# A change to a kernel

A Trainium2 kernel in raw Bass. Each change is traced through the code before it is run; then its result is given, and at the end why.

## The inputs

From the reference program:

~~~python
D_MODEL = 1024
BATCH = 1
SEQ = 512
DEPTH = 1
DEC_BATCH = 8
DEC_SEQ = 1
PAST_LEN = 2048
PAGE_SIZE = 128
HEAD_DIM = 64
MIX_WIDTH = D_MODEL
SGU_GROUPS = (MIX_WIDTH // 2) // HEAD_DIM
ATT_HEADS = (MIX_WIDTH // 2) // HEAD_DIM
SGU_WIDTH = SGU_GROUPS * HEAD_DIM
ATT_WIDTH = ATT_HEADS * HEAD_DIM
PROJ_COLS = 2 * SGU_WIDTH + 3 * ATT_WIDTH
CHUNK = 128
BLOCK = 128
DILATED_PATTERNS = ((128, 1), (512, 4), (2048, 16))
MAX_WINDOW = 2048
ROPE_THETA = 10000.0
N_EXPERT_GROUPS = 4
EXPERTS_PER_GROUP = 8
N_EXPERTS = N_EXPERT_GROUPS * EXPERTS_PER_GROUP
EXPERT_TOP_K = 2
D_EXPERT = 128
EPS = 1e-6
kernel_name = "hybrid_sgu_dilated_attn_hmoe_step"
_drawn_inputs = setup_inputs
def setup_inputs(seed: int = 0) -> dict:
    key = jax.random.key(seed)
    ks = jax.random.split(key, 20)
    f32 = jnp.float32
    nrm = lambda k, shape, scale: jax.random.normal(k, shape, f32) * scale
    buf = min(MAX_WINDOW, PAST_LEN)
    return {
        "x_prompt": nrm(ks[0], (BATCH, SEQ, D_MODEL), 1.0),
        "x_sample": nrm(ks[1], (DEC_BATCH, DEC_SEQ, D_MODEL), 1.0),
        "cache_win_k": nrm(ks[2], (DEPTH, DEC_BATCH, buf, ATT_HEADS, HEAD_DIM), 1.0),
        "cache_win_v": nrm(ks[3], (DEPTH, DEC_BATCH, buf, ATT_HEADS, HEAD_DIM), 1.0),
        "ln1_g": 1.0 + nrm(ks[4], (DEPTH, D_MODEL), 0.02),
        "w_in": nrm(ks[5], (DEPTH, D_MODEL, PROJ_COLS), D_MODEL ** -0.5),
        "sgu_norm_g": 1.0 + nrm(ks[6], (DEPTH, SGU_GROUPS, HEAD_DIM), 0.02),
        "sgu_w": nrm(ks[7], (DEPTH, SGU_GROUPS, CHUNK, CHUNK), CHUNK ** -0.5),
        "sgu_b": 1.0 + nrm(ks[8], (DEPTH, SGU_GROUPS, CHUNK), 0.02),
        "w_out": nrm(ks[9], (DEPTH, MIX_WIDTH, D_MODEL), MIX_WIDTH ** -0.5),
        "ln2_g": 1.0 + nrm(ks[10], (DEPTH, D_MODEL), 0.02),
        "w_router_group": nrm(ks[11], (DEPTH, D_MODEL, N_EXPERT_GROUPS), D_MODEL ** -0.5),
        "b_router_group": nrm(ks[12], (DEPTH, N_EXPERT_GROUPS), 0.01),
        "w_router_expert": nrm(ks[13], (DEPTH, D_MODEL, N_EXPERTS), D_MODEL ** -0.5),
        "b_router_expert": nrm(ks[14], (DEPTH, N_EXPERTS), 0.01),
        "w_gate": nrm(ks[15], (DEPTH, N_EXPERTS, D_MODEL, D_EXPERT), D_MODEL ** -0.5),
        "w_up": nrm(ks[16], (DEPTH, N_EXPERTS, D_MODEL, D_EXPERT), D_MODEL ** -0.5),
        "w_down": nrm(ks[17], (DEPTH, N_EXPERTS, D_EXPERT, D_MODEL), D_EXPERT ** -0.5),
        "lnf_g": 1.0 + nrm(ks[18], (D_MODEL,), 0.02),
    }
def setup_inputs(seed=0):
    import zlib
    import numpy as np
    out = dict(_drawn_inputs(seed))
    spreads = {}
    factors = {'sgu_norm_g': 2.786, 'ln2_g': 2.704, 'b_router_expert': 5.683, 'lnf_g': 2.908}
    for name, (base, spread) in spreads.items():
        noise = np.random.default_rng([zlib.crc32(name.encode()), seed]).standard_normal(out[name].shape)
        drawn = base * np.exp(spread * noise) if base else spread * noise
        out[name] = __import__('jax').numpy.asarray(drawn.astype(out[name].dtype))
    for name, factor in factors.items():
        out[name] = (out[name] * factor).astype(out[name].dtype)
    return out
~~~

## The kernel

This version passes the check below. Parts that the changes do not touch are left out, as marked.

~~~python
from contextlib import ExitStack
import numpy as np
import concourse.bass as bass
from concourse import mybir
F32 = mybir.dt.float32
I32 = mybir.dt.int32
F16 = mybir.dt.float16
ALU = mybir.AluOpType
ACT = mybir.ActivationFunctionType
AX = mybir.AxisListType.X
P = 128
D = 1024
KD = D // P
SEQ = 512
NS = 8
NT = SEQ // P + 1
HEADS, HD = 8, 64
W = HEADS * HD
# ... lines 19 to 25 left out
PAIRS = NE // 2
ROUNDS = -(-(SEQ + NS) // CAP)
TOTAL = ROUNDS * PAIRS
SLOTS = 7
ROWS = SEQ + NS
# ... lines 31 to 33 left out
H_UP, W_UP = 16.0, 64.0
# ... lines 35 to 43 left out
C_M100 = C_IOTA + TOTAL
# ... lines 45 to 47 left out
C_BIND = C_HM + HEADS
C_BINDT = C_BIND + NS
# ... lines 50 to 59 stand in the diff
        delta = (3 - j) * P + r[:, None] - r[None, :]
        count = ((delta >= 0) & (delta <= P)).astype(int)
        for dil in DILATIONS[1:]:
            count += (delta >= 0) & (delta % dil == 0)
        c[:, C_MASK + j * P:C_MASK + (j + 1) * P] = np.where(
            count > 0, np.log(np.maximum(count, 1)) / SCALE, NEG)
    inv = (np.float32(10000.0) ** (-np.arange(HD // 2, dtype=np.float32) * np.float32(2.0) / np.float32(HD))).astype(np.float32)
# ... lines 67 to 69 left out
        at = C_ROPE + t * HD
# ... lines 71 to 84 left out
    for part in range(2):
# ... lines 86 to 113 left out
TURN_BANK = [n % 2 for n in range(TURNS.index(("sgu", 0)))] + [1] * (NT - 1)
TURN_BANK += [n % 2 for n in range(len(TURNS) - len(TURN_BANK))]
TURN = {u: n for n, u in enumerate(TURNS)}
SPLIT = ("h", "sgu")
# ... lines 118 to 126 stand in the diff
FILL = []
for _t in range(1, NT - 1):
    FILL += [("v", _t, part) for part in range(KD)]
FILL += [("part", "v", 0)] + [("u", 0, part) for part in range(KD)] + [("sum", "v", 0)]
for _t in range(1, NT - 1):
    FILL += [("u", _t, part) for part in range(KD)] + [("pv", _t - 1, 0)]
FILL += [("part", "u", 0)] + [("mix", j, 0) for j in range(4)] + [("sum", "u", 0), ("pv", 3, 0)]
# ... lines 134 to 149 left out
    for kind, t, part in fill_of(n):
# ... lines 151 to 158 left out
def build(nc, x_prompt, x_sample, cache_k, cache_v, ln1_g, w_in, sgu_g, sgu_wt, sgu_w, sgu_bt, sgu_b,
# ... lines 160 to 163 left out
    x2_dram = nc.dram_tensor("tokens_between", (ROWS, D), F32, kind="Internal").ap()
    y2_dram = nc.dram_tensor("expert_rows", (2 * ROWS, D), F32, kind="Internal").ap()
    with ExitStack() as ctx:
        def sb(name, shape, dt=F32):
            return ctx.enter_context(nc.sbuf_tensor(name, shape, dt))
        def sem(name):
            return ctx.enter_context(nc.semaphore(name))
        xflat = sb("x", [P, (NT + 1) * D])
        hflat = sb("tokens_split", [P, KD * (SEQ + NS)])
        wflat = sb("weights_split", [P, 2 * KD * W])
        mid = sb("middle", [P, 4096 + 3072 + KD * P + 512])
        big = sb("big", [P, 4 * 6144])
# ... lines 176 to 179 left out
        iota = sb("iota", [P, TOTAL])
# ... lines 181 to 187 left out
        stat = sb("stat", [P, 72])
        epsc = sb("epsc", [P, 1])
        flag = sb("flag", [P, 1], I32)
        def cut(base, at, *shape):
            n = int(np.prod(shape))
            v = base[:, at:at + n]
            if len(shape) == 2:
                return v.rearrange("p (a b) -> p a b", a=shape[0])
            if len(shape) == 3:
                return v.rearrange("p (a b c) -> p a b c", a=shape[0], b=shape[1])
            return v
# ... lines 199 to 238 left out
        wg = wflat[:, :].bitcast(F16).rearrange("p (s a k n) -> p s a k n", s=2, a=2, k=KD)
        pieces_a = [cut(vring, 1024 * i, 2, W) for i in range(3)] + [cut(mid, 7168, 2, W)]
        pieces_b = [cut(big, 4608 + 1024 * i, 2, W) for i in range(PIECES)]
        def pieces(n):
            return pieces_a if n < 4 else pieces_b
        once = wflat[:, 2048:8192].rearrange("p (m e n) -> p m e n", m=3, e=2)
        sixth = mid[:, 2048:8192].rearrange("p (m e n) -> p m e n", m=3, e=2)
# ... lines 246 to 253 stand in the diff
        pt_sb = cut(att, 2048, 2, 512)
        qb = cut(att, 3072, 2, 512)
        rtmp = cut(att, 0, W)
        vr = cut(vring, 0, 2, NPAT, W)
        h2n = [cut(vring, 0, D), cut(vring, D, D), cut(att, 0, D)]
# ... lines 259 to 262 left out
        gvb = gv[:, 0:W]
# ... lines 264 to 266 left out
        at = [0]
        def route(*shape):
            n = int(np.prod(shape))
            v = cut(att, at[0], *shape)
            at[0] += n
            return v
        onehot_p = route(NT * P).bitcast(F16).rearrange("p (a b) -> p a b", a=2 * NT)
        gates, table = route(2, NT), route(2 * TOTAL)
# ... lines 275 to 280 stand in the diff
        ge = route(NT, NG)
        gpick = route(NT, NG)
        gidx = route(NT)
        lmul = route(NT, NE)
        sel = route(NT, EPG)
        sel2 = route(NT, EPG)
        pickt = route(NT, EPG)
# ... lines 288 to 294 left out
        rm, r1, r2, r3 = [route(2 * NT) for _ in range(4)]
        assert at[0] <= 4096
        gates_tmp = cut(wflat, 1536, 3, 2 * NT)
        slot_no = wflat[:, 1566:1566 + 2 * NT]
        tab = table.bitcast(I32)
        val_q = [cut(gv[:, :].bitcast(F16), 0, 2 * NT, 2, PAIRS),
                 cut(wflat[:, 0:1536].bitcast(F16), 0, 2 * NT, 2, TOTAL - PAIRS)]
# ... lines 302 to 311 stand in the diff
        v_in = [sem(f"v_in{i}") for i in range(2)]
        squares, h_ready = sem("squares"), sem("h_ready")
# ... lines 314 to 327 left out
        sample_part, sample_part_copied, sample_sum, small_in = [
            sem(n) for n in ("sample_part", "sample_part_copied", "sample_sum", "small_in")]
# ... lines 330 to 343 stand in the diff
        gidx_copied, sidx_copied = sem("gidx_copied"), sem("sidx_copied")
        x_landed = [sem(f"x_landed{i}") for i in range(2)]
        y_landed = [sem(f"y_landed{i}") for i in range(2)]
        turned, xt_a, xt_d, gu_done, silu_done, hid_done, hid_turned, hid_copied, down_done, y_a, y_d = [
# ... lines 348 to 356 stand in the diff
        w_out_v = w_out.rearrange("a (k p) n -> (a p) k n", p=P)
        gate_v = [w[0].rearrange("e (p k) f -> p e (k f)", k=KD) for w in (w_gate, w_up)]
# ... lines 359 to 361 left out
        def free_wait(eng, n):
            if n >= 2:
                scalar, count = evacuated(n - 2)
                eng.wait_ge(free_a if scalar else free_d, count)
        def left(eng, unit):
            scalar, count = evacuated(UNIT[unit])
            eng.wait_ge(free_a if scalar else free_d, count)
        def wait_turned_out(eng, unit):
            split, count = turned_out(TURN[unit])
            eng.wait_ge(tp_free_d if split else tp_free_a, count)
        def dram_rows(table, t):
            return table[t * P:t * P + rows_of(t), :]
        def gate_up_load(sp, j, m):
            sp.dma_start(places[j % SLOTS][:, m], gate_v[m][:, 2 * j:2 * j + 2, :]).then_inc(gu_in[j % SLOTS], 16)
        def down_load(sp, j):
# ... lines 377 to 384 stand in the diff
            sp.dma_start(x[:, 0, :], xp[0]).then_inc(x_in[0], 16)
            sp.dma_start(gain[:, :], ln1_g.partition_broadcast(P)).then_inc(gain_in, 16)
            def load_w(n):
# ... lines 388 to 398 left out
                for i, dst in enumerate(pieces(n)):
                    sp.dma_start(dst, src[:, 2 * i:2 * i + 2, :]).then_inc(w_loaded[n // 4][i], 16)
                    if n == 0 and i == 0:
                        sp.dma_start(x[:, 1, :], xp[1]).then_inc(x_in[1], 16)
# ... lines 403 to 412 left out
            def load_q(b):
                sp.dma_start(qb[:, b % 2, :], q_dram[b].partition_broadcast(P)).then_inc(kq_in[b % 2], 16)
# ... lines 415 to 422 left out
            sp.dma_start(x[0:NS, NT - 1, :], xs).then_inc(x_in[NT - 1], 16)
            for t in range(2, NT - 1):
                sp.dma_start(x[:, t, :], xp[t]).then_inc(x_in[t], 16)
            sp.dma_start(cos[:, :, :], const[:, C_ROPE:C_ROPE + NT * HD].rearrange("p (t n) -> p t n", t=NT)).then_inc(rope_in, 16)
            sp.dma_start(sin[:, :, :], const[:, C_ROPE + NT * HD:C_LTRI].rearrange("p (t n) -> p t n", t=NT)).then_inc(rope_in, 16)
            sp.dma_start(small[:, :], const[:, C_M100:C_END]).then_inc(small_in, 16)
# ... lines 429 to 435 stand in the diff
            by_chunk = w_router.rearrange("p k n -> (p k) n").rearrange("(c p) n -> p c n", p=P)
            sp.dma_start(wr[:, :, :], by_chunk).then_inc(consts_in, 16)
            sp.dma_start(gcol[:, :], ln2_g.rearrange("(c p) -> p c", p=P), allow_slow_non_contiguous=True).then_inc(gcol_in, 16)
            sp.dma_start(rbias[:, :], b_router.partition_broadcast(P)).then_inc(consts_in, 16)
            sp.dma_start(bcol[:, :], sgu_bt).then_inc(consts_in, 16)
            sp.dma_start(w00[:, :], sgu_w.partition_broadcast(NS)).then_inc(consts_in, 16)
            sp.dma_start(b0[:, :], sgu_b.partition_broadcast(NS)).then_inc(consts_in, 16)
            sp.wait_ge(q_ready, ENTRY.index(NT - 1) + 1)
# ... lines 444 to 455 left out
            sp.dma_start(wt[:, :, :], sgu_wt).then_inc(wt_in, 16)
# ... lines 457 to 460 left out
                load_v(b)
# ... lines 462 to 467 stand in the diff
            sp.wait_ge(prods, NS)
# ... lines 469 to 489 left out
            def store_x(t):
                left(sp, ("out", 2 * t + 1))
                sp.dma_start(dram_rows(x2_dram, t), x[0:rows_of(t), t, :]).then_inc(x_stored, 16)
# ... lines 493 to 497 left out
            sp.wait_ge(x_stored, 16 * NT)
# ... lines 499 to 504 left out
            for t in range(NT):
                sp.wait_ge(h2w[t], 16)
# ... lines 507 to 520 left out
            def reload_down(j, done):
                sp.wait_ge(down_done, done)
                down_load(sp, j)
            reload_gate_up(SLOTS, 1)
            for j in range(SLOTS, PAIRS):
# ... lines 526 to 550 stand in the diff
            for half in range(2):
                cols_ = slice(half * 512, (half + 1) * 512)
                sp.wait_ge(y_ready, NT + half)
                sp.dma_start(yp[LAST_ORDER[-1]][:, cols_], x_end[:, LAST_ORDER[-1], cols_]).then_inc(y_out, 16)
            sp.wait_ge(y_out, 16 * (NT + 1))
        @block.gpsimd
        def _(pool):
            nc.gpsimd.memset(epsc[:], EPS).then_inc(eps_set, 1)
# ... lines 559 to 561 left out
            for b in range(NS):
# ... lines 563 to 569 left out
                nc.gpsimd.tensor_tensor(
                    prod[:, :, :], kring[:, b % 2],
                    qb[:, b % 2, :].unsqueeze(1).to_broadcast([P, NPAT, W]), ALU.mult).then_inc(prods, 1)
            pool.wait_ge(prods, NS)
            nc.gpsimd.memset(ptm[:, :, :, :], 0.0).then_inc(ptm_zeroed, 1)
            pool.wait_ge(wt_in, 16)
            nc.gpsimd.affine_select(out=wt[:, :, :], in_=wt[:, :, :], compare_op=ALU.is_ge, fill=0.0, base=0,
                                    pattern=[[0, HEADS], [1, P]], channel_multiplier=-1).then_inc(wt_mask, 1)
# ... lines 578 to 588 left out
            for t in range(NT):
                pool.wait_ge(h2w[t], 16)
            pool.wait_ge(tab_ready, 1)
            def gather(n, b, first=False):
                if not first:
                    pool.wait_ge(turned, n - 1)
                index = tab[:, n:n + 1] if isinstance(n, int) else idxg[:, b:b + 1]
                if not isinstance(n, int):
                    nc.gpsimd.tensor_copy(index, tab[:, bass.ds(n, 1)]).then_inc(gidx_copied, 1)
                    pool.wait_ge(gidx_copied, n - (PAIRS - 1))
                nc.gpsimd.indirect_dma_start(
                    out=xg[:, b, :], out_offset=None, in_=h2_dram,
                    in_offset=bass.IndirectOffsetOnAxis(ap=index, axis=0),
                    bounds_check=n + (ROWS - 1), oob_is_err=False).then_inc(x_landed[b], 16)
            def scatter(n, b):
                index = tab[:, n + TOTAL:n + TOTAL + 1] if isinstance(n, int) else idxs[:, b:b + 1]
                if not isinstance(n, int):
                    nc.gpsimd.tensor_copy(index, tab[:, bass.ds(n + TOTAL, 1)]).then_inc(sidx_copied, 1)
                    pool.wait_ge(sidx_copied, n - (PAIRS - 1))
                pool.wait_ge(y_a, n + 1)
                pool.wait_ge(y_d, n + 1)
                nc.gpsimd.indirect_dma_start(
                    out=y2_dram, out_offset=bass.IndirectOffsetOnAxis(ap=index, axis=0),
                    in_=yrow[:, b, :], in_offset=None,
                    bounds_check=n + (2 * ROWS - 1), oob_is_err=False).then_inc(y_landed[b], 16)
            def work(base):
                for j in range(4):
                    gather(base + j, j % 2, isinstance(base, int) and j < 2)
# ... lines 617 to 631 stand in the diff
            for s_, n_ in ((out_k, 32), (out_v, 32), (out_s, 16)):
                pool.wait_ge(s_, n_)
        @block.scalar
        def _(act):
            act.dma_start(ident[:, :], const[:, C_IDENT:C_IDENT + P]).then_inc(ident_in, 16)
            def turn(unit, dst):
# ... lines 638 to 641 left out
                nc.scalar.activation(dst, src, ACT.Copy).then_inc(tp_free_a, 1)
            def turn_split(unit, dst):
# ... lines 644 to 647 left out
                nc.scalar.activation(dst, src, ACT.Copy, scale=H_UP).then_inc(turn_high, 1)
            def split_high(n, i):
                act.wait_ge(w_loaded[n // 4][i], 16 * (n % 4 + 1))
                if n >= 2 and i == 0:
                    kind = W_ORDER[n - 2]
                    act.wait_ge(acc_ready, UNIT[("part", kind) if kind in ("v", "u") else (kind, NT - 2)] + 1)
                    if kind in ENTRY_PARTS:
                        act.wait_ge(sample_part, ENTRY_PARTS.index(kind) + 1)
                nc.scalar.activation(wg[:, n % 2, 0, 2 * i:2 * i + 2, :], pieces(n)[i], ACT.Copy,
                                     scale=W_UP).then_inc(w_high, 1)
# ... lines 658 to 710 left out
            def va(t):
                rows = rows_of(t)
# ... lines 713 to 733 left out
            def exps(n):
                width = P * (TASKS[n][0] + 1)
                act.wait_ge(masked_s, n + 1)
                rows = sp_sb[:, n % 4, 0:width]
# ... lines 738 to 745 left out
            def high_att(t):
                act.wait_ge(pv_done, 4 * (t + 1))
                nc.scalar.activation(attT[:, 0, :, cols(t)], ovb[:, :].rearrange("p (c m) -> p c m", c=4), ACT.Copy,
                                     scale=H_UP).then_inc(att_high, 1)
# ... lines 750 to 787 left out
            def square2(t, half):
                n, cols_ = rows_of(t), slice(half * 512, (half + 1) * 512)
# ... lines 790 to 812 left out
            def scale_h2(t):
# ... lines 814 to 816 left out
                rows = h2n[at % 3][0:n, :]
# ... lines 818 to 845 left out
            for i, kt in enumerate(range(BY_COMPARE, 2 * NT)):
                hot = onehot_p[:, kt, :]
                nc.scalar.activation(hot, iota_h, ACT.Abs, scale=-1.0, bias=r1[:, kt:kt + 1]).then_inc(onehots_a, 1)
                act.wait_ge(onehots_a, 2 * i + 1)
                nc.scalar.activation(hot, hot, ACT.Relu, scale=-1.0, bias=1.0).then_inc(onehots_a, 1)
            def copy_x(n, b):
                act.wait_ge(half_turned, n + 1)
                nc.scalar.activation(xT[:, b, 0:4, :], sbk[0][:, :].rearrange("p (k c) -> p k c", k=4),
                                     ACT.Copy).then_inc(xt_a, 1)
            def silu(n, b):
                act.wait_ge(gu_done, n + 1)
                nc.scalar.activation(sg[:, b], (ptb, ovb)[b][:, 0:FE], ACT.Silu).then_inc(silu_done, 1)
            def copy_hidden(n, b):
                act.wait_ge(hid_turned, n + 1)
                nc.scalar.activation(hidT[:, b], (ptb, ovb)[b][:, 2 * FE:2 * FE + P], ACT.Copy).then_inc(hid_copied, 1)
            def copy_y(n, b, first=False):
                act.wait_ge(down_done, n + 1)
                if not first:
                    act.wait_ge(y_landed[b], scattered(n, b))
                nc.scalar.activation(yrow[:, b, 0:512], (acc, tp)[b][0][:, :], ACT.Copy).then_inc(y_a, 1)
            def work(base):
                copy_x(base, 0)
                for j in range(PAIRS):
# ... lines 869 to 886 stand in the diff
                nc.scalar.activation(hflat[0:n, 0:D], x_end[0:n, t, :], ACT.Square, scale=D ** -0.5,
                                     accum_out=stat[0:n, 24 + t:25 + t]).then_inc(sq3, 1)
                act.wait_ge(sq3, squared3(t))
                nc.scalar.activation(stat[0:n, 24 + t:25 + t], stat[0:n, 24 + t:25 + t], ACT.Sqrt,
                                     bias=epsc[0:n, :]).then_inc(rooted, 1)
            def square3_banks(t):
                i = BY_PE.index(t)
                first, second = stat[:, 64 + 2 * i:65 + 2 * i], stat[:, 65 + 2 * i:66 + 2 * i]
                for half, total in enumerate((first, second)):
                    act.wait_ge(rows_gated, 2 * i + half + 1)
                    nc.scalar.activation(hflat[:, half * 512:(half + 1) * 512], (acc, tp)[i][half][:, :], ACT.Square,
                                         scale=D ** -0.5, accum_out=total).then_inc(sq3, 1)
                    if half == 0:
                        act.wait_ge(sq3, squared3(t) - 2)
                        nc.scalar.activation(first, first, ACT.Identity, bias=epsc[:, :]).then_inc(sq3, 1)
                act.wait_ge(sq3, squared3(t))
                nc.scalar.activation(stat[:, 24 + t:25 + t], second, ACT.Sqrt, bias=first).then_inc(rooted, 1)
# ... lines 904 to 909 left out
        def _(dve):
            steps = {dv: 0, dv_more: 0}
            def step(ins, chain=dv):
                steps[chain] += 1
                ins.then_inc(chain, 1)
                dve.wait_ge(chain, steps[chain])
# ... lines 916 to 1006 left out
            def add_mask(n):
# ... lines 1008 to 1012 left out
                V.tensor_tensor_reduce(out=sp_sb[:, n % 4, 0:width], in0=sbk[n % 2][:, 0:width],
                                       in1=mask[:, (3 - i) * P:4 * P], scale=-SCALE, scalar=3.0e38,
                                       op0=ALU.add, op1=ALU.min, accum_out=negm[:, n:n + 1]).then_inc(masked_s, 1)
            def scale_p(n):
# ... lines 1017 to 1019 left out
                rows = sp_sb[:, n % 4, 0:width]
                V.tensor_scalar(rows, rows, den[:, n:n + 1], None, ALU.mult).then_inc(p_scaled, 1)
            def low_att(t):
                dve.wait_ge(att_high, t + 1)
                V.scalar_tensor_tensor(out=attT[:, 1, :, cols(t)], in0=ovb[:, :].rearrange("p (c m) -> p c m", c=4),
                                       scalar=H_UP, in1=attT[:, 0, :, cols(t)],
                                       op0=ALU.mult, op1=ALU.subtract).then_inc(att_low, 1)
            def va(t):
# ... lines 1028 to 1032 left out
                V.tensor_reduce(r8, sqt[0:n].rearrange("p (h n) -> p h n", h=HEADS), AX, ALU.add).then_inc(va_sum, 1)
                dve.wait_ge(va_root, t + 1)
                step(V.reciprocal(y8, r8))
                ins = V.scalar_tensor_tensor(out=inverse_times.rearrange("p (h n) -> p h n", h=HEADS),
                                             in0=z.rearrange("p (h n) -> p h n", h=HEADS), scalar=UNDO,
                                             in1=y8.unsqueeze(2).to_broadcast([n, HEADS, HD]),
                                             op0=ALU.mult, op1=ALU.mult)
                if whole:
                    ins.then_inc(free_d, 1)
                    dve.wait_ge(free_d, evacuated(UNIT[("va", t)])[1])
# ... lines 1043 to 1049 stand in the diff
                    split_low(3, t)
# ... lines 1051 to 1057 stand in the diff
            def g8(v):
                return v.unsqueeze(2).to_broadcast([v.shape[0], HEADS, HD])
# ... lines 1060 to 1062 left out
            def sample_scores():
# ... lines 1064 to 1070 left out
                V.tensor_scalar(stat[0:R, 11:12], stat[0:R, 13:14], -1.0, None, ALU.mult).then_inc(sall_ready, 1)
# ... lines 1072 to 1077 left out
            def sample_columns():
# ... lines 1079 to 1083 left out
                V.tensor_copy(own, tp[1][0:NS, NPAT * R:(NPAT + 1) * R]).then_inc(ptm_ready, 1)
            def mix(j):
                u = UNIT[("mix", j)]
                dve.wait_ge(acc_ready, u + 1)
                for g in range(2):
                    cols_ = slice((2 * j + g) * HD, (2 * j + g + 1) * HD)
# ... lines 1090 to 1297 left out
            V.tensor_scalar(flag[:, :], r2[:, 0:1], float(CAP), None, ALU.is_gt).then_inc(flag_ready, 1)
            for i, t in enumerate(BY_PE):
                for k in range(2):
                    V.tensor_scalar(gate_diag[:, i, k], ident[:, :], gates[:, k, t:t + 1], None, ALU.mult).then_inc(diags_set, 1)
            def copy_x(n, b):
                dve.wait_ge(turned, n + 1)
                V.tensor_copy(xT[:, b, 4:8, :], sbk[1][:, :].rearrange("p (k c) -> p k c", k=4)).then_inc(xt_d, 1)
            def hidden(n, b):
                dve.wait_ge(silu_done, n + 1)
                V.tensor_tensor(hid[:, b], (ptb, ovb)[b][:, FE:2 * FE], sg[:, b], ALU.mult).then_inc(hid_done, 1)
            def copy_y(n, b, first=False):
                dve.wait_ge(down_done, n + 1)
# ... lines 1310 to 1344 stand in the diff
                step(V.reciprocal(v, v))
                return v
            def final_norm(t):
                n = rows_of(t)
                v, xt = inverse3(t), x_end[0:n, t, :]
                V.scalar_tensor_tensor(out=xt, in0=xt, scalar=v, in1=gain_end[0:n, :],
                                       op0=ALU.mult, op1=ALU.mult).then_inc(y_ready, 1)
            def final_norm_banks(t, signals):
                v = inverse3(t)
                for half in range(2):
                    at = slice(half * 512, (half + 1) * 512)
                    ins = V.scalar_tensor_tensor(out=x_end[:, t, at], in0=(acc, tp)[BY_PE.index(t)][half][:, :],
# ... lines 1357 to 1367 stand in the diff
            final_norm_banks(3, 2)
        @block.tensor
        def _(pe):
            T = nc.tensor
            def turns(unit, parts):
# ... lines 1373 to 1386 left out
            def turn_h(t):
                if t == ENTRY[0]:
                    pe.wait_ge(ident_in, 16)
# ... lines 1390 to 1518 left out
            def sample_values(n):
# ... lines 1520 to 1524 left out
                for p_ in range(NPAT):
                    for g in range(2):
                        rows = 32 * (2 * g + (n + p_) % 2)
# ... lines 1528 to 1677 left out
            def keep_on(count):
                for i in range(count):
                    T.matmul(sbk[1][:, 0:2 * P], before_h, half_consts[:, :, :], start=True, stop=True)
# ... lines 1681 to 1733 left out
            def turn_hidden(n, b):
                pe.wait_ge(hid_done, n + 1)
                T.transpose((ptb, ovb)[b][:, 2 * FE:2 * FE + P], hid[:, b], ident[:, :]).then_inc(hid_turned, 1)
            def down(base, j):
                n, b, slot = base + j, j % 2, j % SLOTS
                pe.wait_ge(hid_copied, n + 1)
                pe.wait_ge(down_in[slot], base * LOADS[slot] + 16 * (j // SLOTS + 1))
                if j >= 2 or not isinstance(base, int):
                    pe.wait_ge(y_a, n - 1)
                    pe.wait_ge(y_d, n - 1)
                for half in range(2):
                    for e in range(2):
                        ins = T.matmul((acc, tp)[b][half][e * CAP:(e + 1) * CAP, :], hidT[:, b, e * CAP:(e + 1) * CAP],
                                       places[slot][:, 2, e, half * 512:(half + 1) * 512], start=True, stop=True)
                ins.then_inc(down_done, 1)
            def work(base):
                turn_x(base, 0, isinstance(base, int))
                for j in range(PAIRS):
# ... lines 1752 to 1756 left out
                    if isinstance(base, int) and j == 0:
                        pe.wait_ge(flag_ready, 1)
                        pe.wait_ge(tab_ready, 1)
# ... lines 1760 to 1769 stand in the diff
                pe.wait_ge(tab_ready, 2)
                with pe.Fori(PAIRS, TOTAL - PAIRS + 1, PAIRS) as base:
# ... lines 1772 to 1794 stand in the diff
    return (n - b) * 8 + 16
LOADS = [len(range(slot, PAIRS, SLOTS)) for slot in range(SLOTS)]
# ... lines 1797 to 1831 left out
~~~

## The check

Each version is built for the chip and then run in the instruction-level simulator with its race detector on. The run must end, and the outputs must be finite and agree with the reference within bounds. A version can fail by a data race, a semaphore race, a deadlock, NaN or inf, wrong values, a read of memory that it has not written, or a refusal by the build. The simulator fills memory that was never written with NaN and refuses most reads of bytes that still belong to an earlier tile.

## Change 1, to the kernel above

~~~diff
--- before.py
+++ after.py
@@ -50,10 +50,11 @@
 C_BIND4 = C_BINDT + NS * HEADS
 C_FOLD = C_BIND4 + NS
 C_END = C_FOLD + NS
+C_ZERO = C_END
 def rows_of(t):
     return P if t < NT - 1 else NS
 def constants():
-    c = np.zeros((P, C_END), np.float32)
+    c = np.zeros((P, C_ZERO + D), np.float32)
     r = np.arange(P)
     c[:, C_IDENT:C_IDENT + P] = np.eye(P)
     for j in range(4):
@@ -118,9 +119,11 @@
 def turned_out(n):
     split = TURNS[n][0] in SPLIT
     return split, sum((u[0] in SPLIT) == split for u in TURNS[:n + 1])
-READ_ORDER = [NT - 1, 0, 2, 1, 3]
+READ_ORDER = [NT - 1, 0, 1, 2, 3]
+LATE_ORDER = [NT - 1, 0, 2]
 LAST_ORDER = [NT - 1, 0, 2, 1, 3]
 BY_PE, BY_VECTOR = (1, 3), (0, 2)
+LATE = (PAIRS - 2, PAIRS - 1)
 BY_COMPARE, ODD = 8, 1000
 TASKS = [(i, h) for i in range(4) for h in range(HEADS)]
 TWOS = [(i, c) for i in range(4) for c in range(HEADS // 2)]
@@ -246,8 +249,10 @@
         seventh = xflat[:, :].rearrange("p (m e n) -> p m e n", m=3, e=2)
         places = [ew[:, slot] for slot in range(4)] + [once, sixth, seventh]
         yrow = cut(wflat, 0, 2, D)
-        rows = cut(big, 0, NT, 2, D)
-        x_end, gain_end = cut(big, 12288, NT, D), big[:, 12288 + NT * D:12288 + (NT + 1) * D]
+        rows = cut(big, 12288, NT, 2, D)
+        x_end, gain_end = cut(wflat, 2048, NT, D), wflat[:, 2048 + NT * D:2048 + (NT + 1) * D]
+        late_y = mid[:, 2048:4096].bitcast(F16).rearrange("p (l a n) -> p l a n", l=2, a=2)
+        late_rows = mid[:, 7168:7168 + NT * P].bitcast(F16).rearrange("p (l t n) -> p l t n", l=2, t=NT)
         xg = cut(hflat, 0, 2, D)
         xT = cut(hflat, 2048, 2, KD, P)
         sp_sb = cut(att, 0, 4, 512)
@@ -275,6 +280,11 @@
         rk, par, pair_no, r4 = [route(2 * NT) for _ in range(4)]
         sg, hid, hidT = route(2, FE), route(2, P), route(2, P)
         idxg, idxs = route(2).bitcast(I32), route(2).bitcast(I32)
+        late_pick = route(2 * NT, 2)
+        gate_part = [route(NT).bitcast(F16) for _ in range(3)]
+        gate_left = [route(2 * NT) for _ in range(2)]
+        late_val = route(6 * NT).bitcast(F16).rearrange("p (a v l) -> p a v l", a=2 * NT, v=3)
+        late_gate, late_token = route(2), route(2)
         assert at[0] <= 2048
         L = route(NT, NG + NE)
         gmax, gsum, gp = route(NT), route(NT), route(NT)
@@ -302,10 +312,11 @@
         banks = [ctx.enter_context(nc.psum_tensor(f"bank{i}", [P, 512], F32)) for i in range(8)]
         acc, tp, sbk, ptb, ovb = banks[0:2], banks[2:4], banks[4:6], banks[6], banks[7]
         fin = ptb[:, 512 - 4 * NS:512]
+        late_banks = [sbk, (ptb, ovb)]
         x_in = [sem(f"x_in{t}") for t in range(NT)]
         gain_in = sem("gain_in")
-        ident_in, rope_in, mask_in, consts_in, gv_in, wt_in, wt_mask = [
-            sem(n) for n in ("ident_in", "rope_in", "mask_in", "consts_in", "gv_in", "wt_in", "wt_masked")]
+        ident_in, rope_in, mask_in, consts_in, wt_in, wt_mask = [
+            sem(n) for n in ("ident_in", "rope_in", "mask_in", "consts_in", "wt_in", "wt_masked")]
         w_loaded = [[sem(f"w_piece{i}_in_{place}") for i in range(PIECES)] for place in "ab"]
         kq_in = [sem(f"keys_and_q_in{i}") for i in range(2)]
         q_stored = sem("q_stored")
@@ -330,14 +341,15 @@
         sq2, h2_ready, r_done = sem("sq2"), sem("h2_ready"), sem("router_done")
         gcol_in, wr_scaled, half_ms, times_gain = [sem(n) for n in ("gcol_in", "wr_scaled", "half_ms", "times_gain")]
         rms_inverse, logits_done = sem("rms_inverse"), sem("logits_done")
-        h2w = [sem(f"h2_written{t}") for t in range(NT)]
+        h2w = [sem(f"h2_written_then_rows_in{t}") for t in range(NT)]
         dv, dv_more = sem("vector_step"), sem("vector_step_more_rounds")
         gexp_in, gexp, eexp_in, eexp = sem("gexp_in"), sem("gexp"), sem("eexp_in"), sem("eexp")
         picks, ranks, onehots, tabs, tab_ready, flag_ready, cnt_ready = [
             sem(n) for n in ("picks", "ranks", "onehots", "tabs", "tab_ready", "flag_ready", "cnt_ready")]
         zeroed = sem("zeroed")
+        table_zeroed, late_ready, late_high, late_copied, late_done = [
+            sem(n) for n in ("table_zeroed", "late_ready", "late_high", "late_copied", "late_done")]
         half_turned, slots_ready, onehots_a = sem("half_turned"), sem("slots_ready"), sem("onehots_by_scalar")
-        second_in = [sem(f"second_rows_in{i}") for i in range(2)]
         diags_set, rows_gated = sem("diags_set"), sem("rows_gated")
         gu_in = [sem(f"gate_up_in{i}") for i in range(SLOTS)]
         down_in = [sem(f"down_in{i}") for i in range(SLOTS)]
@@ -348,9 +360,9 @@
             sem(n) for n in ("turned", "x_copied_scalar", "x_copied_vector", "gate_up_done", "silu_done", "hid_done",
                              "hid_turned", "hid_copied", "down_done", "y_copied_scalar", "y_copied_vector")]
         out_k, out_v, out_s, y_out = sem("out_k"), sem("out_v"), sem("out_s"), sem("y_out")
-        rows_in = [sem(f"rows_in{t}") for t in range(NT)]
+        rows_in = h2w
         mixed, sq3, y_ready = sem("mixed"), sem("sq3"), sem("y_ready")
-        x_stored, gain_back = sem("x_stored"), sem("gain_back")
+        x_stored = sem("x_stored")
         xp = x_prompt.rearrange("a (t p) d -> (a t) p d", p=P)
         xs = x_sample.rearrange("b a d -> (b a) d")
         w_in_v = w_in.rearrange("a (k p) n -> (a p) k n", p=P)
@@ -377,8 +389,12 @@
             sp.dma_start(places[j % SLOTS][:, 2], down_v[:, 2 * j:2 * j + 2, :]).then_inc(down_in[j % SLOTS], 16)
         def read_rows(sp, t, k):
             at, n = k * ROWS + t * P, rows_of(t)
-            landed = second_in[BY_PE.index(t)] if k == 1 and t in BY_PE else rows_in[t]
-            sp.dma_start(rows[0:n, t, k], y2_dram[at:at + n, :]).then_inc(landed, 16)
+            sp.dma_start(rows[0:n, t, k], y2_dram[at:at + n, :]).then_inc(rows_in[t], 16)
+        def all_read_again(eng):
+            for t in range(NT):
+                eng.wait_ge(x_in[t], 48)
+                eng.wait_ge(rows_in[t], 80)
+            eng.wait_ge(gain_in, 64)
         block = ctx.enter_context(nc.Block())
         @block.sync
         def _(sp):
@@ -429,7 +445,7 @@
             load_k(0)
             load_w(1)
             load_k(1)
-            sp.dma_start(gvb, sgu_g.partition_broadcast(P)).then_inc(gv_in, 16)
+            sp.dma_start(gvb, sgu_g.partition_broadcast(P)).then_inc(mask_in, 16)
             sp.dma_start(mask, const[:, C_MASK:C_MASK + 4 * P]).then_inc(mask_in, 16)
             sp.dma_start(ltri[:, :], const[:, C_LTRI:C_LTRI + P]).then_inc(consts_in, 16)
             sp.dma_start(iota[:, :], const[:, C_IOTA:C_IOTA + TOTAL]).then_inc(consts_in, 16)
@@ -462,6 +478,9 @@
             load_w(6)
             for b in range(6, NS):
                 load_v(b)
+            for a in range(0, 2 * ROWS, P):
+                n = min(P, 2 * ROWS - a)
+                sp.dma_start(y2_dram[a:a + n, :], const[0:n, C_ZERO:C_ZERO + D]).then_inc(table_zeroed, 16)
             sp.wait_ge(masked_s, len(TASKS))
             sp.wait_ge(s_ready, len(TASKS))
             sp.wait_ge(self_s, 1)
@@ -526,25 +545,32 @@
                 if j + 1 < PAIRS:
                     reload_gate_up(j + 1, j + 2 - SLOTS)
                 reload_down(j, j + 1 - SLOTS)
+            def read_back():
+                for t in READ_ORDER:
+                    sp.dma_start(x_end[0:rows_of(t), t, :], dram_rows(x2_dram, t)).then_inc(x_in[t], 16)
+                sp.dma_start(gain_end, lnf_g.partition_broadcast(P)).then_inc(gain_in, 16)
+            def read_table():
+                for t in READ_ORDER:
+                    for k in range(2):
+                        read_rows(sp, t, k)
+            sp.wait_ge(down_done, PAIRS - 4)
+            read_back()
+            for b in range(2):
+                sp.wait_ge(y_landed[b], 8 * PAIRS - 16)
+            read_table()
             more = sp.value_load(flag[0:1, 0:1], min_val=0, max_val=1)
             with sp.If(more > 0):
+                for t in range(NT):
+                    sp.wait_ge(x_in[t], 32)
+                    sp.wait_ge(rows_in[t], 48)
+                sp.wait_ge(gain_in, 48)
                 with sp.Fori(PAIRS, TOTAL - PAIRS + 1, PAIRS) as base:
                     for j in range(PAIRS):
                         reload(base, j)
                 for b in range(2):
                     sp.wait_ge(y_landed[b], 8 * TOTAL)
-            sp.wait_ge(down_done, PAIRS - 6)
-            for t in READ_ORDER:
-                sp.dma_start(x_end[0:rows_of(t), t, :], dram_rows(x2_dram, t)).then_inc(x_in[t], 16)
-            sp.dma_start(gain_end, lnf_g.partition_broadcast(P)).then_inc(gain_back, 16)
-            for b in range(2):
-                sp.wait_ge(y_landed[b], 8 * PAIRS)
-            for t in (NT - 1,) + BY_VECTOR:
-                for k in range(2):
-                    read_rows(sp, t, k)
-            for k in range(2):
-                for t in BY_PE:
-                    read_rows(sp, t, k)
+                read_back()
+                read_table()
             for i, t in enumerate(LAST_ORDER[:-1]):
                 sp.wait_ge(y_ready, i + 1)
                 sp.dma_start(yp[t] if t < NT - 1 else ys, x_end[0:rows_of(t), t, :]).then_inc(y_out, 16)
@@ -617,15 +643,23 @@
                 for j in range(PAIRS):
                     if j + 4 < PAIRS:
                         gather(base + (j + 4), j % 2)
+                    if isinstance(base, int) and j in LATE:
+                        continue
                     if j >= 2 or not isinstance(base, int):
                         pool.wait_ge(y_landed[j % 2], base * 8 + 16 * (j // 2))
                     scatter(base + j, j % 2)
                 for b in range(2):
-                    pool.wait_ge(y_landed[b], base * 8 + 8 * PAIRS)
+                    pool.wait_ge(y_landed[b], base * 8 + 8 * PAIRS - (16 if isinstance(base, int) else 0))
+            pool.wait_ge(table_zeroed, 16 * ((2 * ROWS + P - 1) // P))
             work(0)
             pool.wait_ge(flag_ready, 1)
             more = pool.value_load(flag[0:1, 0:1], min_val=0, max_val=1)
             with pool.If(more > 0):
+                pool.wait_ge(late_copied, 4)
+                for j in LATE:
+                    scatter(j, j % 2)
+                for b in range(2):
+                    pool.wait_ge(y_landed[b], 8 * PAIRS)
                 pool.wait_ge(tab_ready, 2)
                 with pool.Fori(PAIRS, TOTAL - PAIRS + 1, PAIRS) as base:
                     work(base)
@@ -869,18 +903,36 @@
                     silu(base + j, j % 2)
                     if j < EARLY_ROWS:
                         copy_x(base + (j + 1), (j + 1) % 2)
-                    if j >= 1:
+                    if isinstance(base, int) and j - 1 in LATE:
+                        late_y_high(LATE.index(j - 1))
+                    elif j >= 1:
                         copy_y(base + (j - 1), (j - 1) % 2, isinstance(base, int) and j <= 2)
                     copy_hidden(base + j, j % 2)
                     if EARLY_ROWS <= j + 1 < PAIRS - 1:
                         copy_x(base + (j + 2), j % 2)
-                copy_y(base + (PAIRS - 1), 1)
+                if isinstance(base, int):
+                    late_y_high(1)
+                else:
+                    copy_y(base + (PAIRS - 1), 1)
+            def late_y_high(i):
+                n = LATE[i]
+                act.wait_ge(down_done, n + 1)
+                act.wait_ge(late_ready, 2)
+                for half in range(2):
+                    nc.scalar.activation(late_y[:, i, 0, half * 512:(half + 1) * 512], (acc, tp)[i][half][:, :], ACT.Copy,
+                                         scale=late_gate[:, i:i + 1]).then_inc(late_high, 1)
+                act.wait_ge(late_high, 2 * i + 2)
+                nc.scalar.activation(stat[:, 71:72], epsc[:, :], ACT.Copy).then_inc(y_a, 1)
             work(0)
             act.wait_ge(flag_ready, 1)
             more = act.value_load(flag[0:1, 0:1], min_val=0, max_val=1)
             with act.If(more > 0):
+                for i in range(2):
+                    act.wait_ge(y_landed[i], 8 * PAIRS - 16)
+                    nc.scalar.activation(yrow[:, i, 0:512], (acc, tp)[i][0][:, :], ACT.Copy).then_inc(late_copied, 1)
                 with act.Fori(PAIRS, TOTAL - PAIRS + 1, PAIRS) as base:
                     work(base)
+                all_read_again(act)
             def square3(t):
                 n = rows_of(t)
                 act.wait_ge(mixed, LAST_ORDER.index(t) + 1)
@@ -1043,7 +1095,7 @@
                 else:
                     step(ins)
                 V.tensor_tensor(vn[0:n, t], inverse_times, gvb[0:n], ALU.mult).then_inc(va_ready, 1)
-            dve.wait_ge(gv_in, 16)
+            dve.wait_ge(mask_in, 32)
             for t in range(NT):
                 va(t)
                 if t < PIECES:
@@ -1051,7 +1103,7 @@
                 if t == 0:
                     own_scores()
                 elif t == 1:
-                    dve.wait_ge(mask_in, 16)
+                    dve.wait_ge(mask_in, 32)
                     dve.wait_ge(self_s, 1)
                     add_mask(0)
                     add_mask(1)
@@ -1310,35 +1362,100 @@
                 if not first:
                     dve.wait_ge(y_landed[b], scattered(n, b))
                 V.tensor_copy(yrow[:, b, 512:1024], (acc, tp)[b][1][:, :]).then_inc(y_d, 1)
+            def late_gates():
+                for i, j in enumerate(LATE):
+                    V.tensor_scalar(late_pick[:, :, i], pair_no, float(j), None, ALU.is_equal)
+                flat = gates.rearrange("p k t -> p (k t)")
+                step(V.tensor_scalar(gate_part[0], flat, 2.0 ** 14, None, ALU.mult))
+                step(V.scalar_tensor_tensor(out=gate_left[0], in0=flat, scalar=2.0 ** 14, in1=gate_part[0],
+                                            op0=ALU.mult, op1=ALU.subtract))
+                step(V.tensor_scalar(gate_part[1], gate_left[0], 2.0 ** 11, None, ALU.mult))
+                step(V.scalar_tensor_tensor(out=gate_left[1], in0=gate_left[0], scalar=2.0 ** 11, in1=gate_part[1],
+                                            op0=ALU.mult, op1=ALU.subtract))
+                step(V.tensor_scalar(gate_part[2], gate_left[1], 2.0 ** 11, None, ALU.mult))
+                for v in range(3):
+                    ins = V.tensor_tensor(late_val[:, :, v, :], gate_part[v].unsqueeze(2).to_broadcast([P, 2 * NT, 2]),
+                                          late_pick, ALU.mult)
+                ins.then_inc(late_ready, 1)
+            def late_slots():
+                dve.wait_ge(late_done, 1)
+                parts = ovb[:, 400:406].rearrange("p (v l) -> p v l", v=3)
+                V.tensor_copy(late_token, tab[:, LATE[0]:LATE[0] + 2])
+                step(V.tensor_copy(late_gate, parts[:, 1, :]))
+                step(V.scalar_tensor_tensor(out=late_gate, in0=parts[:, 2, :], scalar=2.0 ** -11, in1=late_gate,
+                                            op0=ALU.mult, op1=ALU.add))
+                step(V.scalar_tensor_tensor(out=late_gate, in0=late_gate, scalar=2.0 ** -11, in1=parts[:, 0, :],
+                                            op0=ALU.mult, op1=ALU.add))
+                V.tensor_scalar(late_gate, late_gate, 2.0 ** -14, None, ALU.mult).then_inc(late_ready, 1)
+            def late_onehots(i):
+                dve.wait_ge(down_done, PAIRS - 3)
+                for t in range(NT):
+                    V.tensor_scalar(late_rows[:, i, t, :], iota[:, 0:P], late_token[:, i:i + 1], -float(P * t),
+                                    ALU.subtract, ALU.is_equal).then_inc(late_ready, 1)
+            def late_y_low(i):
+                n = LATE[i]
+                dve.wait_ge(down_done, n + 1)
+                for half in range(2):
+                    dve.wait_ge(late_high, 2 * i + half + 1)
+                    at = slice(half * 512, (half + 1) * 512)
+                    ins = V.scalar_tensor_tensor(out=late_y[:, i, 1, at], in0=(acc, tp)[i][half][:, :],
+                                                 scalar=late_gate[:, i:i + 1], in1=late_y[:, i, 0, at],
+                                                 op0=ALU.mult, op1=ALU.subtract)
+                ins.then_inc(y_d, 1)
             def work(base):
                 copy_x(base, 0)
                 for j in range(PAIRS):
                     hidden(base + j, j % 2)
                     if j < EARLY_ROWS:
                         copy_x(base + (j + 1), (j + 1) % 2)
-                    if j >= 1:
+                    if isinstance(base, int) and j - 1 in LATE:
+                        late_y_low(LATE.index(j - 1))
+                    elif j >= 1:
                         copy_y(base + (j - 1), (j - 1) % 2, isinstance(base, int) and j <= 2)
                     if EARLY_ROWS <= j + 1 < PAIRS - 1:
                         copy_x(base + (j + 2), j % 2)
-                copy_y(base + (PAIRS - 1), 1)
+                    if isinstance(base, int):
+                        if j == 3:
+                            late_gates()
+                        elif j == 6:
+                            late_slots()
+                        elif j >= PAIRS - 3 and j < PAIRS - 1:
+                            late_onehots(j - (PAIRS - 3))
+                if isinstance(base, int):
+                    late_y_low(1)
+                else:
+                    copy_y(base + (PAIRS - 1), 1)
             work(0)
             more = dve.value_load(flag[0:1, 0:1], min_val=0, max_val=1)
             with dve.If(more > 0):
+                for i in range(2):
+                    dve.wait_ge(y_landed[i], 8 * PAIRS - 16)
+                    V.tensor_copy(yrow[:, i, 512:1024], (acc, tp)[i][1][:, :]).then_inc(late_copied, 1)
                 for b in range(2):
                     dve.wait_ge(y_landed[b], 8 * PAIRS)
                 more_tables()
                 with dve.Fori(PAIRS, TOTAL - PAIRS + 1, PAIRS) as base:
                     work(base)
-            dve.wait_ge(gain_back, 16)
+                dve.wait_ge(down_done, TOTAL)
+                V.memset(mid[:, 2048:4096], 0.0).then_inc(late_copied, 1)
+                V.memset(mid[:, 7168:7168 + NT * P], 0.0).then_inc(late_copied, 1)
+                all_read_again(dve)
             def add_rows(t):
                 n = rows_of(t)
                 xt = x_end[0:n, t, :]
                 dve.wait_ge(x_in[t], 32)
-                dve.wait_ge(rows_in[t], 32)
+                dve.wait_ge(rows_in[t], 48)
                 step(V.scalar_tensor_tensor(out=xt, in0=rows[0:n, t, 0], scalar=gates[0:n, 0, t:t + 1], in1=xt,
                                             op0=ALU.mult, op1=ALU.add))
-                V.scalar_tensor_tensor(out=xt, in0=rows[0:n, t, 1], scalar=gates[0:n, 1, t:t + 1], in1=xt,
-                                       op0=ALU.mult, op1=ALU.add).then_inc(mixed, 1)
+                step(V.scalar_tensor_tensor(out=xt, in0=rows[0:n, t, 1], scalar=gates[0:n, 1, t:t + 1], in1=xt,
+                                            op0=ALU.mult, op1=ALU.add))
+            def add_late(t):
+                n, at = rows_of(t), LATE_ORDER.index(t)
+                dve.wait_ge(late_done, at + 2)
+                for half in range(2):
+                    cols_ = slice(half * 512, (half + 1) * 512)
+                    ins = V.tensor_tensor(x_end[0:n, t, cols_], x_end[0:n, t, cols_], late_banks[at % 2][half][0:n, :], ALU.add)
+                ins.then_inc(mixed, 1)
             def inverse3(t):
                 v = stat[0:rows_of(t), 24 + t:25 + t]
                 dve.wait_ge(rooted, 2 * NT + LAST_ORDER.index(t) + 1)
@@ -1357,11 +1474,14 @@
                                                  scalar=v, in1=gain_end[:, at], op0=ALU.mult, op1=ALU.mult)
                     if half == 1 or signals == 2:
                         ins.then_inc(y_ready, 1)
-            dve.wait_ge(gain_back, 16)
+            dve.wait_ge(gain_in, 48)
             add_rows(NT - 1)
             add_rows(0)
+            add_late(NT - 1)
+            add_rows(2)
             final_norm(NT - 1)
-            add_rows(2)
+            add_late(0)
+            add_late(2)
             final_norm(0)
             final_norm(2)
             final_norm_banks(1, 1)
@@ -1760,10 +1880,20 @@
                     turn_hidden(base + j, j % 2)
                     if EARLY_ROWS <= j + 1 < PAIRS - 1:
                         turn_x(base + (j + 2), j % 2)
+                    if isinstance(base, int) and j == 4:
+                        late_gate_sums()
                 down(base, PAIRS - 1)
+            def late_gate_sums():
+                pe.wait_ge(late_ready, 1)
+                for kt in range(2 * NT):
+                    n = rows_of(kt % NT)
+                    ins = T.matmul(ovb[:, 400:406], onehot_p[0:n, kt, :], late_val[0:n, kt, :, :],
+                                   start=kt == 0, stop=kt == 2 * NT - 1)
+                ins.then_inc(late_done, 1)
             work(0)
             more = pe.value_load(flag[0:1, 0:1], min_val=0, max_val=1)
             with pe.If(more > 0):
+                pe.wait_ge(late_copied, 4)
                 pe.wait_ge(y_a, PAIRS)
                 pe.wait_ge(y_d, PAIRS)
                 table_sums(1, PAIRS, TOTAL)
@@ -1772,23 +1902,55 @@
                     work(base)
                 pe.wait_ge(y_a, TOTAL)
                 pe.wait_ge(y_d, TOTAL)
-            pe.wait_ge(y_a, PAIRS)
-            pe.wait_ge(y_d, PAIRS)
-            for i, t in enumerate(BY_PE):
+                pe.wait_ge(late_copied, 6)
+                all_read_again(pe)
+            def x_rows(i):
+                t = BY_PE[i]
                 pe.wait_ge(x_in[t], 32)
                 for half in range(2):
                     T.matmul((acc, tp)[i][half][:, :], ident[:, :], x_end[:, t, half * 512:(half + 1) * 512],
                              start=True, stop=False)
-            keep_on(90)
-            pe.wait_ge(diags_set, 2 * len(BY_PE))
-            for k in range(2):
-                for i, t in enumerate(BY_PE):
-                    pe.wait_ge(rows_in[t] if k == 0 else second_in[i], 16)
+            def late_products(t, i, banks_, start, stop):
+                n = rows_of(t)
+                pe.wait_ge(late_ready, 2 + 2 * NT)
+                for half in range(2):
+                    for part in range(2):
+                        ins = T.matmul(banks_[half][0:n, :], late_rows[:, i, t, 0:n],
+                                       late_y[:, i, part, half * 512:(half + 1) * 512],
+                                       start=start and part == 0, stop=stop and part == 1)
+                return ins
+            def late_tile(at):
+                t = LATE_ORDER[at]
+                if at >= 2:
+                    pe.wait_ge(mixed, at - 1)
+                for i in range(2):
+                    ins = late_products(t, i, late_banks[at % 2], i == 0, i == 1)
+                ins.then_inc(late_done, 1)
+            def gated(i):
+                t = BY_PE[i]
+                for k in range(2):
+                    pe.wait_ge(rows_in[t], 48)
                     for half in range(2):
                         ins = T.matmul((acc, tp)[i][half][:, :], gate_diag[:, i, k], rows[:, t, k, half * 512:(half + 1) * 512],
                                        start=False, stop=k == 1)
                         if k == 1:
                             ins.then_inc(rows_gated, 1)
+            pe.wait_ge(y_a, PAIRS - 1)
+            pe.wait_ge(y_d, PAIRS - 1)
+            x_rows(0)
+            late_products(BY_PE[0], 0, acc, False, False)
+            pe.wait_ge(y_a, PAIRS)
+            pe.wait_ge(y_d, PAIRS)
+            late_tile(0)
+            late_tile(1)
+            late_products(BY_PE[0], 1, acc, False, False)
+            pe.wait_ge(diags_set, 2 * len(BY_PE))
+            gated(0)
+            late_tile(2)
+            x_rows(1)
+            for i in range(2):
+                late_products(BY_PE[1], i, tp, False, False)
+            gated(1)
 def scattered(n, b):
     return (n - b) * 8
 def gathered(n, b):
~~~

### Trace

1. Hunks in order.
   - `C_ZERO` adds D zero columns to `constants()`. `READ_ORDER`, `LATE_ORDER` and `LATE=(14,15)` are set.
   - `rows` moves to big 12288. `x_end` and `gain_end` move to wflat 2048. `late_y` and `late_rows` are placed in mid.
   - New routes are cut in att. `gv_in`, `gain_back` and `second_in` merge into `mask_in`, `gain_in` and `rows_in = h2w`.
   - SP zeroes `y2_dram` and reads back earlier. Pool skips scatters 14 and 15.
   - ACT and DVE turn those pairs into gated fp16 high and low parts. PE sums late gates in `ovb[:, 400:406]` and adds late rows in acc, tp, sbk, ptb and ovb.
   - The overflow branches re-scatter, zero and re-read.

2. Att space. `ptb[:, FE:2*FE]` feeds `hid[:, b]` of P columns, so FE=128. With CAP=64, ROUNDS=9 and TOTAL=144. Before the change: 640+10+288+40+256+256+256+4=1750. Added: 20+15+20+30+4=89, giving 1839, under the 2048 assert. `late_val` needs 10·3·2=60 halves, and 30 words hold them.

3. Weight slots. Slots 2 and 3 are big 12288..24576, slot 4 is wflat 2048..8192, and slot 5 is mid 2048..8192.
   - `x_end` plus gain take wflat 2048..8192. Slot 4's last pair is 11, and `sp.wait_ge(down_done, PAIRS - 4)` means pairs 0..11 are down.
   - `rows` takes big 12288..22528, whose last pairs are 9 and 10, also covered. Pairs 14 and 15 use slots 0 and 1, below 12288.
   - `late_y` (mid 2048..4096) and `late_rows` (mid 7168..7808) lie in slot 5, whose last pair is 12. `late_onehots` waits for `down_done` 13 and `late_y` is written after 15.

4. Zeroing. `range(0, 1040, 128)` gives 9 DMAs, the last of 16 rows, so 144 counts. Pool waits 16·((1040+127)//128)=144 before any scatter. A token picked by a late pair therefore reads a zero row, never an unwritten one.

5. Semaphore totals. `rows_in[t]` is 16 from the h2 write plus 32, giving 48, matching `add_rows` and `gated`. The old waits for 16 precede the scatters whose `y_landed` gates `read_table`, so later increments cannot meet them. `x_in` reaches 32. `gain_in` is waited at 48, which needs 32 beforehand; the second gain load is in left-out lines. `mask_in` is waited at 32, and its two loads are issued back to back with no wait between, so the earlier wait cannot block.

6. Scatters. Each parity has 7 non-late scatters, 112 = 8·16−16. SP and Pool both wait 112. No copy to `yrow` occurs for 14 and 15 in `work(0)`.

7. Late gates. The gate times 2^14 stays at most 16384 in fp16. The residual is at most 8, and times 2^11 is at most 16384 again. `late_slots` forms (p0+2^-11(p1+2^-11 p2))·2^-14, the inverse. Empty slots sum to 0. `late_ready` goes 1 (gates), 2 (slots), then 5+5 to 12 = 2+2·NT. DVE reaches `late_gates` at j=3 and PE needs it at j=4. PE gives `late_done` 1 and DVE needs it at j=6. No cycle.

8. Does `start=kt == 0` on ovb damage an open group? At j=4 the pair-4 work is in ptb. Pair 3's `hidT` copy was awaited by `down(3)` through `hid_copied`. Pair 5's later start clears bits of ovb, not data, so columns 400..405 survive until j=6; pair columns end at 384.

9. Could the DVE read of ovb in `late_slots` meet a PE write of the same bank? At j=6 DVE has done `copy_x(8)`, and PE may go on to pair 7's gate and up matmuls in ovb columns 0..255. No printed wait orders PE behind `late_slots`. Bytes are disjoint, but the Trainium skill's PSUM page says a TensorE write and VectorE read on one bank and quadrant collide whatever the columns. The gate-up lines are left out, so a wait there cannot be excluded. This stays an open risk, real where the checker works per bank rather than per byte.

10. Late products. `late_y_high(0)` runs at ACT j=15 after `down(14)`, before `copy_hidden(15)`. `turn_hidden(15)` needs only `hidden(15)`, which precedes `late_y_low(0)`. DVE waits on `late_high` 2i+half+1, so ACT's and DVE's reads for `late_y` never meet in one bank. `y_a` and `y_d` reach 15 and then 16, once per pair, and the dummy write at `stat[:, 71:72]` fits width 72. PE takes acc after 15 and tp after 16.

11. One-hots. (iota − token) == −128t is true where iota = token−128t. `late_rows` is [slot, token] and serves as stationary, giving [token, D]. The fp16 operands match each other. High plus low keeps about 22 bits. A pad slot has gate 0 times a finite y.

12. Final order. `late_tile(0)` uses sbk, idle since pair 15's rows were copied. `late_tile(1)` uses ptb and ovb, idle after `hid_copied` 16. `late_tile(2)` waits for `mixed` 1, signalled by `add_late(4)`. DVE's `final_norm(4)` needs ACT's root after `mixed` 1. `add_late(0)` needs `late_done` 3, and `add_late(2)` needs 4, which follows `gated(0)` on rows already being read. Tiles 4, 0, 2 match `LAST_ORDER`. acc gets x, late 0, late 1 and gated rows with one start per bank.

13. Overflow. About 32 rows per expert against CAP 64 makes this branch unlikely. There SP could reload slot 5 while `late_y` is still being written; the deciding reload lines are left out.

14. Weighing. The buffers, counts and arithmetic close. The riskiest new access is the `ovb[:, 400:406]` read at j=6: its data is ordered by `dve.wait_ge(late_done, 1)`, and its bytes are untouched by pair 7, though its bank is not shown to be quiet. The forecast is that the version passes, with a bank conflict as the main alternative.

Verdict before the run: it passes the check (chance of passing: 66 in 100).

### Result

The version failed with a data race.

~~~text
PsumBankConflict: PSUM bank conflict (core 0): DVE READ(bank7) and the earlier PE WRITE(bank7) both use PSUM bank 7, partitions 0-31, and nothing orders them: the earlier instruction is PE instruction #1667 and engine DVE is only synchronized with PE instructions through #1658.
Prior Instruction I-5354 :  PE Matmult wait:S[x_copied_vector]>=8 out=[dt.float32@bank7_set:[[512, 64], [1, 256]]] in=[dt.float32@big_set+512:[[24576, 128], [2048, 2], [1, 128]], dt.float32@tokens_split_set+3584:[[4160, 128], [1, 64]]] start_tensor_calc=False stop_tensor_calc=False tile_size=(128, 64) tile_position=(0, 0) 
Current Instruction I-2862 : DVE TensorCopy out=[dt.float32@middle_set+1835:[[8704, 128], [1, 2]]] in=[dt.float32@bank7_set+402:[[512, 128], [1, 2]]]  update:S[vector_step]++1
  Fi
~~~

## Trying a fix

Step 9 found this: the DVE TensorCopy from `bank7_set+402` is `late_slots` reading `parts[:, 1, :]`; PE #1667, waiting for `x_copied_vector` 8, is pair 7's product. The reads can be made to end before `copy_x(7)` and `hidden(5)` release PE, and start after `silu(5)`.

~~~diff
--- before.py
+++ after.py
@@ -1379,4 +1379,5 @@
                 ins.then_inc(late_ready, 1)
             def late_slots():
+                dve.wait_ge(silu_done, 6)
                 dve.wait_ge(late_done, 1)
                 parts = ovb[:, 400:406].rearrange("p (v l) -> p v l", v=3)
@@ -1406,4 +1407,6 @@
                 copy_x(base, 0)
                 for j in range(PAIRS):
+                    if isinstance(base, int) and j == 5:
+                        late_slots()
                     hidden(base + j, j % 2)
                     if j < EARLY_ROWS:
@@ -1418,6 +1421,4 @@
                         if j == 3:
                             late_gates()
-                        elif j == 6:
-                            late_slots()
                         elif j >= PAIRS - 3 and j < PAIRS - 1:
                             late_onehots(j - (PAIRS - 3))
~~~

After `silu_done` 6, pair 5's products and ScalarE read are finished; PE's next write to `ovb` needs `hid_done` 6, which `hidden(5)` gives only after the stepped reads. `late_done` 1 comes from PE's j = 4, so no cycle is visible. Counts and space stay the same. The likely remaining risk is a second fault behind this one, in the final tiles or in waits on merged semaphores such as `gain_in`, whose second increment is left out. Chance of passing: 77 in 100.

The patched version stopped with an error in the simulator.

~~~text
RuntimeError: Attempt to update semaphore #187 h2_written_then_rows_in4 but it's being used by a software dma
~~~

### A second try, on top of the first

The bank conflict of the first try no longer shows; a fault that it hid now does. The message says that semaphore #187, `h2_written_then_rows_in4`, is updated while a software DMA uses it. `rows_in = h2w` set this off: the h2 write that raises it to 16 stands in left-out lines and likely goes out from Pool, while `read_rows` raises it from SP, and `READ_ORDER` begins with tile 4. All five entries share the slip. A repair can give the row reads semaphores that only SP's DMAs raise. Five new ones would add to the total, so `x_in[t]` serves, which SP has raised twice already. It reaches 32 with `x_end` and 64 with the two row reads. Since `x_rows` and `add_rows` wait for 32, SP must see 32 before it issues the row reads. The overflow counts become 80 and 112.

~~~diff
--- before.py
+++ after.py
@@ -342,5 +342,5 @@
         gcol_in, wr_scaled, half_ms, times_gain = [sem(n) for n in ("gcol_in", "wr_scaled", "half_ms", "times_gain")]
         rms_inverse, logits_done = sem("rms_inverse"), sem("logits_done")
-        h2w = [sem(f"h2_written_then_rows_in{t}") for t in range(NT)]
+        h2w = [sem(f"h2_written{t}") for t in range(NT)]
         dv, dv_more = sem("vector_step"), sem("vector_step_more_rounds")
         gexp_in, gexp, eexp_in, eexp = sem("gexp_in"), sem("gexp"), sem("eexp_in"), sem("eexp")
@@ -361,5 +361,5 @@
                              "hid_turned", "hid_copied", "down_done", "y_copied_scalar", "y_copied_vector")]
         out_k, out_v, out_s, y_out = sem("out_k"), sem("out_v"), sem("out_s"), sem("y_out")
-        rows_in = h2w
+        rows_in = x_in
         mixed, sq3, y_ready = sem("mixed"), sem("sq3"), sem("y_ready")
         x_stored = sem("x_stored")
@@ -393,6 +393,5 @@
         def all_read_again(eng):
             for t in range(NT):
-                eng.wait_ge(x_in[t], 48)
-                eng.wait_ge(rows_in[t], 80)
+                eng.wait_ge(rows_in[t], 112)
             eng.wait_ge(gain_in, 64)
         block = ctx.enter_context(nc.Block())
@@ -550,6 +549,7 @@
                     sp.dma_start(x_end[0:rows_of(t), t, :], dram_rows(x2_dram, t)).then_inc(x_in[t], 16)
                 sp.dma_start(gain_end, lnf_g.partition_broadcast(P)).then_inc(gain_in, 16)
-            def read_table():
+            def read_table(count):
                 for t in READ_ORDER:
+                    sp.wait_ge(x_in[t], count)
                     for k in range(2):
                         read_rows(sp, t, k)
@@ -558,10 +558,9 @@
             for b in range(2):
                 sp.wait_ge(y_landed[b], 8 * PAIRS - 16)
-            read_table()
+            read_table(32)
             more = sp.value_load(flag[0:1, 0:1], min_val=0, max_val=1)
             with sp.If(more > 0):
                 for t in range(NT):
-                    sp.wait_ge(x_in[t], 32)
-                    sp.wait_ge(rows_in[t], 48)
+                    sp.wait_ge(rows_in[t], 64)
                 sp.wait_ge(gain_in, 48)
                 with sp.Fori(PAIRS, TOTAL - PAIRS + 1, PAIRS) as base:
@@ -571,5 +570,5 @@
                     sp.wait_ge(y_landed[b], 8 * TOTAL)
                 read_back()
-                read_table()
+                read_table(80)
             for i, t in enumerate(LAST_ORDER[:-1]):
                 sp.wait_ge(y_ready, i + 1)
@@ -1446,5 +1445,5 @@
                 xt = x_end[0:n, t, :]
                 dve.wait_ge(x_in[t], 32)
-                dve.wait_ge(rows_in[t], 48)
+                dve.wait_ge(rows_in[t], 64)
                 step(V.scalar_tensor_tensor(out=xt, in0=rows[0:n, t, 0], scalar=gates[0:n, 0, t:t + 1], in1=xt,
                                             op0=ALU.mult, op1=ALU.add))
@@ -1931,5 +1930,5 @@
                 t = BY_PE[i]
                 for k in range(2):
-                    pe.wait_ge(rows_in[t], 48)
+                    pe.wait_ge(rows_in[t], 64)
                     for half in range(2):
                         ins = T.matmul((acc, tp)[i][half][:, :], gate_diag[:, i, k], rows[:, t, k, half * 512:(half + 1) * 512],
~~~

Only SP's printed loads now raise `x_in`, and the simulator already accepted the `x_end` loads on it before it stopped at the row reads. Each wait for 32 is safe: the row reads' increments follow SP's own wait for the counted ones. The total of 64 is 16 + 16 + 32. The new waits on SP close no cycle. The risk left is the untested tail, `late_tile` and `gated`, where a third fault could still hide. Chance of passing: 77 in 100.

The patched version passed the check.

The run confirms both repairs in the simulator; it was not run on a chip. The first hands `ovb` over through `hid_done`. Its `silu_done` wait is one that `hidden(5)` makes anyway, but it has to stand before the reads: it keeps them behind pair 5's products and ScalarE's read of the same bank. The second replaces the merge with `h2w` by one with `x_in` and makes each tile's row reads wait for its `x_end` load, an overlap given up. That Pool issues the h2 writes was inferred from left-out lines. The overflow counts 80 and 112 are not shown to have run.

## Why change 1 failed

Disjoint columns do not make a shared bank safe: the Trainium skill's PSUM page says that a TensorE write and a VectorE access on one bank and quadrant at once raise `PSUM_COLLISION`, with wrong data for the reader. Before the change each reader of `ovb` in the pair loop stood in the chain `gu_done`, `silu_done`, `hid_done`, `hid_copied`, and nothing read the spare columns. Whether the two accesses overlap in time on a chip is not run.

The second fault has another rule: the simulator refuses an update from elsewhere to a semaphore that a software DMA uses. It is not a matter of an h2 write still in flight: Pool waits for `h2w[t]` at 16 before its first gather, long before the row reads. The Trainium skill's DMA page agrees in spirit: dedicate one semaphore to a DMA, and have it at 0 at first use. Before the change the row reads had `rows_in` and `second_in` of their own. What a chip does with the mixed semaphore is not shown.

The trace in hindsight. The forecast was wrong. Step 9 found the pair and the rule, then left it open because a left-out line might hold a wait. Step 14 then called the version a pass with the bank "not shown to be quiet".

The printed code could have closed it. The gate-up lines stand outside the diff, so they predate `late_ready` and cannot wait on it. Pair 7's gate-up cannot wait on `hid_done` 8 either, since `hidden(7)` needs its result. The `xt_d` signal that it does need, 8, is given by `copy_x` for pair 7, which DVE reaches before `late_slots` in trip 6 whatever the left-out value of `EARLY_ROWS` is. Step 9 also made the risk depend on how the checker works, though the page it cited already says that columns do not matter.

Step 8 checked that no open group is damaged and that columns 400 to 405 keep their data. It did not ask whether the bank stays free of PE writes.

Step 5 counted `rows_in[t]` to 48 and checked the order of the waits. It did not ask which kind of DMA raises each part of that count, so it passed over the second fault in `rows_in = h2w`.

Step 2's total of 1839 is borne out: `late_gate` begins four words below the end, the message's `middle_set+1835`. Step 13's overflow question stays unsettled: the patched version changes counts in that branch, but not the order between the reload of slot 5 and `late_y`.

To carry over. When a change parks a small result in spare columns of a PSUM bank that a pipeline keeps using, check that every access to that bank and quadrant by another engine is ordered either before the parked result's reads or after the last of them, so that the first TensorE write after those reads waits for a signal given after the last one. Surviving data and disjoint columns are not enough. When a change merges semaphores, check who raises each one as well as the totals.
